# A change to a kernel

A Trainium2 kernel in raw Bass. Each change is traced through the code before it is run; then its result is given, and at the end why.

## The inputs

From the reference program:

~~~python
D_MODEL = 1024
BATCH = 1
SEQ = 2048
DEPTH = 2
CHUNK = 64
D_MIX = D_MODEL
N_GROUPS = 4
GROUP_W = D_MIX // N_GROUPS
HEAD_DIM = 64
N_HEADS_G = GROUP_W // HEAD_DIM
FOX_BLOCK = 128
SWA_WINDOW = 128
SWA_CHUNKS = SWA_WINDOW // CHUNK
SWA_KV_HEADS = 2
KV_W = SWA_KV_HEADS * HEAD_DIM
RWKV_LORA = 64
RWKV_PRE = 3 * GROUP_W + 2 * RWKV_LORA
CONV_WIDTH = 3
ROPE_THETA = 10000.0
EPS = 1e-6
RWKV_LN_EPS = 64e-5
IN_COLS = (GROUP_W, GROUP_W, GROUP_W, N_HEADS_G, GROUP_W,
           RWKV_PRE, GROUP_W,
           GROUP_W, KV_W, KV_W, GROUP_W,
           GROUP_W, GROUP_W, GROUP_W, GROUP_W)
D_IN = 3 * GROUP_W + N_HEADS_G + GROUP_W + RWKV_PRE + GROUP_W + GROUP_W + 2 * KV_W + GROUP_W + 4 * GROUP_W
kernel_name = "hybrid_fox_rwkv7_swa_shortconv_trunk"
_drawn_inputs = setup_inputs
def setup_inputs(seed: int = 0) -> dict:
    key = jax.random.key(seed)
    ks = jax.random.split(key, 24)
    f32 = jnp.float32
    L = DEPTH
    def nrm(k, shape, scale):
        return jax.random.normal(k, shape, f32) * scale
    return {
        "x": nrm(ks[0], (BATCH, SEQ, D_MODEL), 1.0),
        "norm_g": 1.0 + nrm(ks[1], (L, D_MODEL), 0.02),
        "w_in": nrm(ks[2], (L, D_MODEL, D_IN), D_MODEL ** -0.5),
        "fox_b_f": 2.0 + nrm(ks[3], (L, N_HEADS_G), 0.5),
        "fox_q_norm": 1.0 + nrm(ks[4], (L, HEAD_DIM), 0.02),
        "fox_k_norm": 1.0 + nrm(ks[5], (L, HEAD_DIM), 0.02),
        "rwkv_mu": jax.random.uniform(ks[6], (L, RWKV_PRE), f32),
        "rwkv_w0": -3.0 + nrm(ks[7], (L, GROUP_W), 0.5),
        "rwkv_w_up": nrm(ks[8], (L, RWKV_LORA, GROUP_W), 0.1 * RWKV_LORA ** -0.5),
        "rwkv_a0": nrm(ks[9], (L, GROUP_W), 0.1),
        "rwkv_a_up": nrm(ks[10], (L, RWKV_LORA, GROUP_W), 0.5 * RWKV_LORA ** -0.5),
        "rwkv_k_k": 0.85 + nrm(ks[11], (L, GROUP_W), 0.05),
        "rwkv_k_a": 1.0 + nrm(ks[12], (L, GROUP_W), 0.05),
        "rwkv_r_k": nrm(ks[13], (L, N_HEADS_G, HEAD_DIM), 0.1),
        "rwkv_ln_g": 1.0 + nrm(ks[14], (L, GROUP_W), 0.02),
        "rwkv_ln_b": nrm(ks[15], (L, GROUP_W), 0.02),
        "swa_sinks": nrm(ks[16], (L, N_HEADS_G), 0.5),
        "swa_q_norm": 1.0 + nrm(ks[17], (L, HEAD_DIM), 0.02),
        "swa_k_norm": 1.0 + nrm(ks[18], (L, HEAD_DIM), 0.02),
        "conv_w": nrm(ks[19], (L, CONV_WIDTH, GROUP_W), CONV_WIDTH ** -0.5),
        "w_out": nrm(ks[20], (L, D_MIX, D_MODEL), D_MIX ** -0.5),
    }
def setup_inputs(seed=0):
    import zlib
    import numpy as np
    out = dict(_drawn_inputs(seed))
    spreads = {}
    factors = {'fox_q_norm': 8.0,
     'fox_k_norm': 8.0,
     'rwkv_w_up': 8.0,
     'rwkv_a0': 3.029,
     'rwkv_k_k': 4.39,
     'rwkv_ln_g': 7.222,
     'rwkv_ln_b': 6.724,
     'swa_sinks': 8.0,
     'swa_q_norm': 8.0,
     'swa_k_norm': 8.0}
    for name, (base, spread) in spreads.items():
        noise = np.random.default_rng([zlib.crc32(name.encode()), seed]).standard_normal(out[name].shape)
        drawn = base * np.exp(spread * noise) if base else spread * noise
        out[name] = __import__('jax').numpy.asarray(drawn.astype(out[name].dtype))
    for name, factor in factors.items():
        out[name] = (out[name] * factor).astype(out[name].dtype)
    return out
~~~

## The kernel

This version passes the check below. Parts that the changes do not touch are left out, as marked.

~~~python
import concourse.bass as bass
from concourse import mybir
from contextlib import ExitStack
import numpy as np
F32 = mybir.dt.float32
F32R = mybir.dt.float32r
BF16 = mybir.dt.bfloat16
ALU = mybir.AluOpType
ACT = mybir.ActivationFunctionType
AX = mybir.AxisListType
L, T, DM = 2, 2048, 1024
GW, HD, NH = 256, 64, 4
DIN = 3972
KC = DM // 128
TB = 512
# ... lines 16 to 18 left out
CH = 64
# ... lines 20 to 23 left out
C_GN, C_CW, C_SINK, C_BF, NPAR = 29, 36, 42, 46, 47
# ... lines 25 to 29 left out
class Phase:
# ... lines 31 to 37 left out
    def sb(self, n, shape, dt=F32):
        return self.ctx.enter_context(self.nc.sbuf_tensor(f"{self.name}_{n}", shape, dt))
    def ps(self, n, shape, dt=F32):
        return self.ctx.enter_context(self.nc.psum_tensor(f"{self.name}_{n}", shape, dt))
    def sem(self, n):
        self.sems.append(self.nc.alloc_semaphore(f"{self.name}_{n}"))
# ... lines 44 to 47 left out
class Projector:
# ... lines 49 to 68 left out
    def act_split(self, act, q, m=128):
# ... lines 70 to 73 left out
        self.nc.scalar.activation(self.w_hi[q][:, :, 0:m], self.raw[:, :, 0:m], ACT.Copy).then_inc(self.whi_rdy, 1)
# ... lines 75 to 79 left out
    def pe_tile(self, pe, q, m=128, par=None, frees=0):
        M = self.nc.tensor.matmul
# ... lines 82 to 107 left out
    def sp_store(self, sp, r, b, m=128, par=None):
# ... lines 109 to 112 left out
def phase_project(nc, l, x, w_in, par, consts, projT, h_hi, h_lo):
    with ExitStack() as ctx:
        P = Phase(nc, ctx, f"pj{l}")
        two = range(2)
        pars, ident = P.sb("pars", [128, NPAR]), P.sb("ident", [128, 128])
        NX, NG, BT = 4, 3, TB // 128
# ... lines 119 to 125 left out
        names = ("c_in", "c_rdy", "z_st", "r_rdy", "x_rdy", "pt_rdy", "hg_rdy", "hi_rdy", "lo_rdy")
# ... lines 127 to 139 left out
        def _(sp):
# ... lines 141 to 145 left out
            sp.dma_start(ident[:], consts[:, 0:128]).then_inc(s["c_in"], 16)
# ... lines 147 to 169 left out
        def _(act):
            A = nc.scalar.activation
# ... lines 172 to 176 left out
            for t in range(NT + 2):
                if t < NT:
                    act.wait_ge(x_in[t % NX], 16 * (t // NX + 1))
                    A(sq[:], xb[t % NX][:], ACT.Square, accum_out=ms[:, t:t + 1])
                    act.drain()
                    A(rst[:, t:t + 1], ms[:, t:t + 1], ACT.Ln, bias=eps[:], scale=1.0 / DM)
                    act.drain()
                    A(rst[:, t:t + 1], rst[:, t:t + 1], ACT.Exp, scale=-0.5).then_inc(s["r_rdy"], 1)
                if t > 1:
                    act.wait_ge(s["hg_rdy"], t - 1)
                    A(h_hi[:, :, (t - 2) * 128:(t - 1) * 128], hg[(t - 2) % NG][:], ACT.Copy).then_inc(s["hi_rdy"], 1)
# ... lines 188 to 212 left out
        def _(pe):
            pe.wait_ge(s["c_in"], 32)
            def turn(t):
                pe.wait_ge(s["x_rdy"], t + 1)
                if t > 1:
                    pe.wait_ge(s["hg_rdy"], t - 1)
                for k in range(KC):
                    ins = nc.tensor.transpose(pt[t % 2][:, k, :], xb[t % NX][:, k * 128:(k + 1) * 128], ident[:])
# ... lines 221 to 238 left out
        def _(v):
# ... lines 240 to 245 left out
            for t in range(NT + 3):
                if t < NT:
                    v.wait_ge(s["r_rdy"], t + 1)
                    V.tensor_scalar(xb[t % NX][:], xb[t % NX][:], rst[:, t:t + 1], None, ALU.mult).then_inc(s["x_rdy"], 1)
# ... lines 250 to 265 left out
assert sum(n for _, n in PREP_FILL) == sum(n for _, n in SCAN_FILL) == 3 * KC * NB
def units_done(plan, stage):
    unit, before = 3 * KC, 0
# ... lines 269 to 272 left out
def phase_rwkv_prep(nc, l, projT, par, lora, consts, rw, pend, w_in, h_hi, h_lo):
    with ExitStack() as ctx:
        P = Phase(nc, ctx, f"rp{l}")
        two = range(2)
# ... lines 277 to 402 left out
        def _(act):
            A = nc.scalar.activation
            C = nc.scalar.copy
# ... lines 406 to 409 left out
            def body(i, q, row, follows):
# ... lines 411 to 414 left out
                A(th, xs[0:64, 6, :], ACT.Tanh).then_inc(s["th_rdy"], 1)
# ... lines 416 to 418 left out
                for p in two:
                    A(lw[:, p, :], pw[:, p, :], ACT.Tanh, bias=half[:, C_W0 + p:C_W0 + p + 1], scale=0.5)
                for p in two:
                    ins = A(ta2[:, p, :], pa[:, p, :], ACT.Tanh, bias=half[:, C_A0 + p:C_A0 + p + 1], scale=0.5)
# ... lines 423 to 426 left out
                A(pi[:], cum[:], ACT.Exp, scale=-1.0)
                A(pq[:], cmp_[:], ACT.Exp)
                A(pp[:], cum[:], ACT.Exp).then_inc(s["exp_rdy"], 1)
                act.wait_ge(s["mx_rdy"], 1)
                act.sem_inc(s["mx_rdy"], -1)
                A(nrm, nrm, ACT.Ln)
                act.drain()
                A(nrm, nrm, ACT.Exp, scale=-0.5).then_inc(s["nrm_rdy"], 1)
# ... lines 435 to 446 left out
        def _(pe):
            M = nc.tensor.matmul
# ... lines 449 to 476 left out
def phase_rwkv_scan(nc, l, rw, pend, consts, masks, mixT, w_in, projT, h_hi, h_lo):
    with ExitStack() as ctx:
        P = Phase(nc, ctx, f"rs{l}")
        two = range(2)
        half = [slice(0, 64), slice(64, 128)]
        ident = P.sb("ident", [128, 128])
# ... lines 483 to 515 left out
        def _(sp):
            sp.dma_start(ident[:], consts[:, 0:128]).then_inc(s["c_in"], 16)
# ... lines 518 to 548 left out
        def _(pe):
            pe.wait_ge(s["c_in"], 112)
            pe.wait_ge(s["i_ok"], 1)
            M, Tr = nc.tensor.matmul, nc.tensor.transpose
# ... lines 553 to 563 left out
            def body(t, row, e):
# ... lines 565 to 573 left out
                for j in range(4):
                    for p in two:
                        ins = Tr(bk[:, 3 + j // 2, (2 * (j % 2) + p) * 128:(2 * (j % 2) + p + 1) * 128], nat[e][:, j, p, :], ident[:])
# ... lines 577 to 616 left out
                for c, rdy, done, f in ((0, "s2_d", "s_m", "c0"), (1, "s_d", "s2_m", "c1")):
# ... lines 618 to 627 left out
                    ins.then_inc(s[done], 1)
                    fill(f)
                take(pe, s["yn_d"])
                for p in two:
                    ins = Tr(bk[:, 3, p * 128:(p + 1) * 128], yq[:, 2 * p:2 * p + 2, :], ident[:])
# ... lines 633 to 636 left out
        def _(v):
# ... lines 638 to 647 left out
            def body(t, row, e):
# ... lines 649 to 687 left out
                V.tensor_reduce(ym[:, :, 0], yt[:], AX.X, ALU.add)
                v.drain()
                V.scalar_tensor_tensor(yc[:], ym[:].to_broadcast([128, NH, 64]), -1.0 / HD, yt[:], ALU.mult, ALU.add)
# ... lines 691 to 693 left out
                V.tensor_reduce(yv[:, :, 0], yq[:], AX.X, ALU.add)
                v.drain()
                V.tensor_scalar(yv[:], yv[:], 1.0 / HD, LN_EPS, ALU.mult, ALU.add)
# ... lines 697 to 702 left out
        def _(act):
# ... lines 704 to 707 left out
            C, A = nc.scalar.copy, nc.scalar.activation
# ... lines 709 to 712 left out
            def body(t, nxt, e):
# ... lines 714 to 753 left out
                A(yv[:], yv[:], ACT.Ln)
                act.drain()
                A(yv[:], yv[:], ACT.Exp, scale=-0.5)
# ... lines 757 to 767 left out
def phase_head_norm(nc, l, projT, par, consts, rope, fa):
    with ExitStack() as ctx:
        P = Phase(nc, ctx, f"hn{l}")
        tiles = [(r * 128, False) for r in range(4)] + [(R_SQ + r * 128, True) for r in range(3)]
        NX, NR = len(tiles), 2 * len(tiles)
# ... lines 773 to 775 left out
        gather, spread = P.sb("gather", [128, NX, NR]), P.sb("spread", [NR, NX, 128])
# ... lines 777 to 780 left out
        rs, sw = P.sb("rs", [NR, T]), P.sb("sw", [128, T])
# ... lines 782 to 789 left out
        def _(sp):
# ... lines 791 to 793 left out
            sp.dma_start(spread[:], consts[0:NR, C_SPREAD:NCONST].rearrange("p (j c) -> p j c", j=NX)).then_inc(s["c_in"], 16)
# ... lines 795 to 808 left out
        def _(act):
            A = nc.scalar.activation
            for j in range(NX):
# ... lines 812 to 815 left out
                A(sq[j % 2][:], x[j][:], ACT.Square).then_inc(sq_rdy[j % 2], 1)
                if j == 1:
                    act.wait_ge(s["z_rdy"], 1)
                    act.sem_inc(s["z_rdy"], -1)
                    A(g[:], g[:], ACT.Exp, scale=-1.0)
                    act.drain()
                    A(g[:], g[:], ACT.Ln, bias=1.0).then_inc(s["e_rdy"], 1)
            act.wait_ge(s["cum_rdy"], 1)
            act.sem_inc(s["cum_rdy"], -1)
            A(F4[:, 0, :].bitcast(F32R), g[:], ACT.Copy, scale=-1.0).then_inc(s["fhi_rdy"], 1)
            act.wait_ge(s["v_rdy"], 1)
            act.sem_inc(s["v_rdy"], -1)
            A(rs[:], rs[:], ACT.Ln)
            act.drain()
            A(rs[:], rs[:], ACT.Exp, scale=-0.5).then_inc(s["r_rdy"], 1)
        @block.tensor
        def _(pe):
            M = nc.tensor.matmul
            for q in range(2):
                pe.sem_inc(sq_free[q], 1)
            pe.wait_ge(s["c_in"], 64)
            for j in range(NX):
                pe.wait_ge(sq_rdy[j % 2], 1)
                pe.sem_inc(sq_rdy[j % 2], -1)
                for c in range(0, T, TB):
                    ins = M(bk[0][0:NR, c:c + TB], gather[:, j, :], sq[j % 2][:, c:c + TB], start=(j == 0), stop=(j == NX - 1))
                ins.then_inc(sq_free[j % 2], 1)
            pe.drain().then_inc(s["ss_rdy"], 1)
            pe.wait_ge(s["r_rdy"], 1)
            pe.sem_inc(s["r_rdy"], -1)
            for n, (j, turn) in enumerate(steps):
                pe.wait_ge(s["bk_free"], 1)
                pe.sem_inc(s["bk_free"], -1)
                for c in range(0, T, TB):
                    if turn:
                        ins = M(bk[n % 2][:, c:c + TB], perm[:], x[j][:, c:c + TB], start=True, stop=True)
                    else:
                        ins = M(bk[n % 2][:, c:c + TB], spread[:, j, :], rs[:, c:c + TB], start=True, stop=True)
                ins.then_inc(s["bk_rdy"], 1)
        @block.vector
        def _(v):
            V = nc.vector
            v.wait_ge(s["f_in"], 16)
            v.sem_inc(s["f_in"], -16)
            v.wait_ge(s["c_in"], 64)
            V.tensor_scalar(f[:], f[:], pars[0:4, C_BF:C_BF + 1], None, ALU.add)
            v.drain()
            V.scalar_tensor_tensor(g[:], f[:], -1.0, f[:], ALU.mult, ALU.max).then_inc(s["z_rdy"], 1)
            V.tensor_copy(gsc[:], pars[:, C_GN:C_GN + 7])
            v.drain()
            for c in (0, 4):
                V.tensor_scalar(gsc[:, c:c + 2], gsc[:, c:c + 2], HD ** -0.5, None, ALU.mult)
            V.memset(one[:], 1.0)
            V.memset(F4[:, 2:4, :], 1.0)
            v.wait_ge(s["e_rdy"], 1)
            v.sem_inc(s["e_rdy"], -1)
            V.scalar_tensor_tensor(f[:], f[:], 0.0, g[:], ALU.min, ALU.subtract)
            v.drain()
            V.tensor_tensor_scan(g[:], one[:], f[:], 0.0, ALU.mult, ALU.add).then_inc(s["cum_rdy"], 1)
            v.wait_ge(s["fhi_rdy"], 1)
            v.sem_inc(s["fhi_rdy"], -1)
            V.scalar_tensor_tensor(F4[:, 1, :], g[:], -1.0, F4[:, 0, :], ALU.mult, ALU.subtract).then_inc(s["F_rdy"], 1)
            v.wait_ge(s["ss_rdy"], 1)
            v.sem_inc(s["ss_rdy"], -1)
            V.tensor_scalar(rs[:], bk[0][0:NR, :], 1.0 / HD, EPS, ALU.mult, ALU.add).then_inc(s["v_rdy"], 1)
            v.drain().then_inc(s["bk_free"], 2)
            for n, (j, turn) in enumerate(steps):
                v.wait_ge(s["bk_rdy"], 1)
                v.sem_inc(s["bk_rdy"], -1)
                if turn:
                    if j == 4:
                        v.wait_ge(s["rope_in"], 16)
                        v.sem_inc(s["rope_in"], -16)
                    v.drain()
                    V.tensor_tensor(sw[:], bk[n % 2][:], cs[:, 1, :], ALU.mult).then_inc(s["bk_free"], 1)
                    V.tensor_tensor(x[j][:], x[j][:], cs[:, 0, :], ALU.mult)
                    v.drain()
                    V.tensor_tensor(x[j][:], x[j][:], sw[:], ALU.add).then_inc(s["o_rdy"], 1)
                else:
                    V.scalar_tensor_tensor(x[j][:], x[j][:], gsc[:, j:j + 1], bk[n % 2][:], ALU.mult, ALU.mult).then_inc(s["bk_free"], 1)
                    if not tiles[j][1]:
                        v.drain().then_inc(s["o_rdy"], 1)
def phase_fox(nc, l, projT, fa, consts, mixT):
    with ExitStack() as ctx:
        P = Phase(nc, ctx, f"fx{l}")
        two = range(2)
        NQ, QT = T // TB, TB // 128
        NR = 2 * NQ
        KX = HD + 3
        ident, cm = P.sb("ident", [128, 128]), P.sb("cm", [128, 128])
        identb, cmb = P.sb("identb", [128, 128], BF16), P.sb("cmb", [128, 128], BF16)
        ones = P.sb("ones", [128, HD])
        rq, rk = ([P.sb(f"{n}{h}", [HD, 2, TB]) for h in two] for n in ("rq", "rk"))
        rv = P.sb("rv", [128, 2, TB])
# ... lines 910 to 920 stand in the diff
        ST = [P.ps(f"ST{h}", [128, TB]) for h in two]
        O, LT = P.ps("O", [128, TB]), P.ps("LT", [128, TB])
        names = ("c_in", "c_rdy", "a_split", "d_split", "p_split", "s_rdy", "m_rdy", "x_rdy",
                 "lt_rdy", "lt_free", "l_rdy", "v_rdy", "t_rdy", "p_rdy", "pv_done", "add_d", "add_p", "rl_rdy", "o_free", "rl_free", "yo_rdy")
        s = {n: P.sem(n) for n in names}
        raw_in, v_in, yo_st = ([P.sem(f"{n}{b}") for b in two] for n in ("raw_in", "v_in", "yo_st"))
        block = ctx.enter_context(nc.Block())
        stat = [[(t, c) for t in range(QT * Q, QT * Q + QT) for c in range(Q + 1)] for Q in range(NQ)]
        keys = [QT * Q + QT for Q in range(NQ)]
# ... lines 930 to 959 stand in the diff
            R, j = tiles[n]
            return R % NQ > 0 and j % 2 == 1
        adds_p = [sum(by_pool(i) for i in range(n + 1)) for n in range(len(tiles))]
        adds_d = [n + 1 - adds_p[n] for n in range(len(tiles))]
        @block.sync
        def _(sp):
            sp.dma_start(ident[:], consts[:, 0:128]).then_inc(s["c_in"], 16)
            sp.dma_start(cm[:], consts[:, 1024:1152]).then_inc(s["c_in"], 16)
            def store(R):
                p, Q = R // NQ, R % NQ
                sp.wait_ge(s["yo_rdy"], R + 1)
                sp.dma_start(mixT[2 * p * HD:2 * p * HD + 128, Q * TB:(Q + 1) * TB], yo[:, R % 2]).then_inc(yo_st[R % 2], 16)
            for R in range(NR):
                p, b = R // NQ, R % NQ
                cols, tok = slice(b * TB, (b + 1) * TB), slice(PAD + b * TB, PAD + (b + 1) * TB)
                if R > 1:
                    sp.wait_ge(s["a_split"], R - 1)
                    sp.wait_ge(s["d_split"], R - 1)
                    sp.wait_ge(s["p_split"], R - 1)
                for h in two:
                    r = (2 * p + h) * HD
                    sp.dma_start(rq[h][:, R % 2], projT[R_FQ + r:R_FQ + r + HD, tok]).then_inc(raw_in[R % 2], 16)
# ... lines 982 to 988 stand in the diff
            for R in range(NR - 4, NR):
                store(R)
            for q in two:
                sp.wait_ge(yo_st[q], 16 * NQ)
        @block.gpsimd
        def _(pool):
            G = nc.gpsimd
            G.memset(ones[:], 1.0)
            G.memset(LS[:], 1.0)
            pool.drain()
            for p in two:
                for h in two:
                    G.tensor_copy(Q2[p][h][HD:KX, :], LS[HD:KX, 0, 0:1].to_broadcast([KX - HD, T]))
            pool.drain().then_inc(s["c_rdy"], 1)
            nt = 0
            for k, R, x in order:
                p, Q = R // NQ, R % NQ
                if k == "r":
                    pool.wait_ge(raw_in[R % 2], 96 * (R // 2 + 1))
                    pool.drain()
                    for h in two:
                        ins = G.tensor_copy(Q1[p][h][HD:128, Q * TB:(Q + 1) * TB], rq[h][:, R % 2])
                    ins.then_inc(s["p_split"], 1)
                if k == "m":
                    if by_pool(nt):
                        lo = max(0, x - QT * Q) * 128
                        pool.wait_ge(s["p_rdy"], 2 * (nt + 1))
# ... lines 1016 to 1022 stand in the diff
                    nt += 1
        @block.tensor
        def _(pe):
            M, Tr = nc.tensor.matmul, nc.tensor.transpose
            pe.wait_ge(s["c_in"], 32)
            pe.wait_ge(s["c_rdy"], 2)
            ns = nt = 0
            late = None
            def values(R, j, i):
                p, Q = R // NQ, R % NQ
                lo = max(0, j - QT * Q) * 128
                pe.wait_ge(s["p_rdy"], 2 * (i + 1))
                if j == 0 and R > 0:
                    pe.wait_ge(s["o_free"], R)
                for h in two:
                    ins = M(O[64 * h:64 * h + 64, lo:TB], vs[p][:, j, 64 * h:64 * h + 64], prob[i % NP][:, h, lo:TB], start=(j == 0), stop=(j == keys[Q] - 1))
                ins.then_inc(s["pv_done"], 1)
            for k, R, x in order:
# ... lines 1041 to 1048 stand in the diff
                if k == "s":
                    t, c = stat[Q][x]
                    w = width(t, c)
                    if x == 0:
                        pe.wait_ge(s["a_split"], R + 1)
                        pe.wait_ge(raw_in[R % 2], 96 * (R // 2 + 1))
                    if ns > 1:
                        pe.wait_ge(s["m_rdy"], ns - 1)
                    for h in two:
                        ins = M(SS[ns % 2][:, h, 0:w], Q2[p][h][0:HD + 2, t * 128:(t + 1) * 128], K2[p][h][0:HD + 2, c * TB:c * TB + w], start=True, stop=(c < Q))
                        if c == Q:
                            ins = M(SS[ns % 2][:, h, w - 128:w], identb[:], cmb[:], start=False, stop=True)
                    ins.then_inc(s["s_rdy"], 1)
# ... lines 1062 to 1072 stand in the diff
                    if x == 0:
                        pe.wait_ge(s["d_split"], R + 1)
                        pe.wait_ge(s["p_split"], R + 1)
                        pe.wait_ge(s["l_rdy"], R + 1)
                        pe.wait_ge(s["v_rdy"], R + 1)
                    for h in two:
                        if nt > 0:
                            pe.wait_ge(s["p_rdy"], 2 * nt - 1 + h)
                        o, a, b = ST[h][:, lo:TB], slice(x * 128, (x + 1) * 128), slice(Q * TB + lo, (Q + 1) * TB)
                        M(o, K1[p][h][:, a], Q1[p][h][:, b], start=True, stop=False)
                        ins = M(o, K2[p][h][:, a], Q2[p][h][:, b], start=False, stop=not diag)
                        if diag:
                            ins = M(ST[h][:, lo:lo + 128], cmb[:], identb[:], start=False, stop=True)
                        ins.then_inc(s["t_rdy"], 1)
                    if late is not None:
                        values(*late)
                    late = (R, x, nt)
                    nt += 1
                if k == "o" and R == NR - 1:
                    values(*late)
                if k == "u":
                    n = last[R] - 1
# ... lines 1095 to 1101 stand in the diff
                        for h in two:
                            ins = M(LT[64 * h:64 * h + 64, :], ones[:], sump[R % 2][:, h, :], start=False, stop=True)
                    ins.then_inc(s["lt_rdy"], 1)
        @block.vector
        def _(v):
            V = nc.vector
            v.wait_ge(s["c_in"], 32)
            V.tensor_copy(identb[:], ident[:])
            V.tensor_copy(cmb[:], cm[:])
            v.drain().then_inc(s["c_rdy"], 1)
            ns = nt = 0
            late = None
            def add(R, j, i):
                if by_pool(i):
                    return
                Q = R % NQ
                lo = max(0, j - QT * Q) * 128
# ... lines 1119 to 1125 stand in the diff
                    V.tensor_tensor(sumd[R % 2][:, :, lo:TB], sumd[R % 2][:, :, lo:TB], prob[i % NP][:, :, lo:TB], ALU.add).then_inc(s["add_d"], 1)
            for k, R, x in order:
                p, Q = R // NQ, R % NQ
                if k == "r":
                    c = slice(Q * TB, (Q + 1) * TB)
                    v.wait_ge(s["a_split"], R + 1)
                    for h in two:
                        V.tensor_tensor(Q1[p][h][0:HD, c], rq[h][:, R % 2], Q2[p][h][0:HD, c].bitcast(F32), ALU.subtract)
# ... lines 1134 to 1140 stand in the diff
                    t, c = stat[Q][x]
                    v.wait_ge(s["s_rdy"], ns + 1)
                    V.tensor_reduce(nm[p][:, :, t, c:c + 1], SS[ns % 2][:, :, 0:width(t, c)], AX.X, ALU.max, negate=True).then_inc(s["m_rdy"], 1)
# ... lines 1144 to 1152 stand in the diff
                    late = (R, x, nt)
                    nt += 1
# ... lines 1155 to 1167 stand in the diff
        def _(act):
            A = nc.scalar.activation
            nc.scalar.preload_act_table_set("natural_log_exp_and_others")
# ... lines 1171 to 1177 stand in the diff
                act.drain()
                A(rl[:], rl[:], ACT.Exp, scale=-1.0).then_inc(s["rl_rdy"], 1)
            for k, R, x in order:
                p, Q = R // NQ, R % NQ
                c = slice(Q * TB, (Q + 1) * TB)
                if k == "r":
                    act.wait_ge(raw_in[R % 2], 96 * (R // 2 + 1))
                    if R == 0:
                        act.wait_ge(s["c_rdy"], 2)
                    for h in two:
                        A(Q2[p][h][0:HD, c], rq[h][:, R % 2], ACT.Copy)
                        A(K2[p][h][0:HD, c], rk[h][:, R % 2], ACT.Copy)
                    for h in two:
# ... lines 1191 to 1200 stand in the diff
                        act.wait_ge(s["pv_done"], nt - NP + 1)
                        act.wait_ge(s["add_d"], adds_d[nt - NP])
                        if adds_p[nt - NP]:
                            act.wait_ge(s["add_p"], adds_p[nt - NP])
                    for h in two:
                        act.wait_ge(s["t_rdy"], 2 * nt + 1 + h)
                        A(prob[nt % NP][:, h, lo:TB], ST[h][:, lo:TB], ACT.Exp).then_inc(s["p_rdy"], 1)
                    nt += 1
                if k == "u":
                    inverse(R)
def phase_swa_out(nc, l, projT, rw, par, consts, mixT, w_out, source, target):
    with ExitStack() as ctx:
        P = Phase(nc, ctx, f"so{l}")
        two = range(2)
        half = [slice(0, 64), slice(64, 128)]
        GC = 4
        B = GC * CH
        N = T // B
        KO = (0, 1, 2, 3, 6, 7, 4, 5)
        PAIRS = KO[0::2]
        wo_hi, wo_lo = P.sb("wo_hi", [128, KC, DM], F32R), P.sb("wo_lo", [128, KC, DM], F32R)
        raw = [P.sb(f"raw{e}", [128, DM]) for e in two]
        ident, pars = P.sb("ident", [128, 128]), P.sb("pars", [128, NPAR])
        identb, none = P.sb("identb", [128, 128], BF16), P.sb("none", [128, CH], BF16)
        sink = P.sb("sink", [128, 2, 1])
        q = [P.sb(f"q{e}", [128, 2, B]) for e in two]
        k, v = ([P.sb(f"{n}{e}", [128, PAD + B]) for e in two] for n in ("k", "v"))
        va, pt = P.sb("va", [128, GC, 128]), P.sb("pt", [128, 2, GC, 128])
        pr = [P.sb(f"pr{e}", [128, 2, GC, 128]) for e in two]
        mx, es, ls = ([P.sb(f"{n}{e}", [128, 2, GC]) for e in two] for n in ("mx", "es", "ls"))
        y, g = ([P.sb(f"{n}{e}", [128, KC, B]) for e in two] for n in ("y", "g"))
        cv = [P.sb(f"cv{e}", [128, 3, 2, B + 2]) for e in two]
        bv = [P.sb(f"bv{e}", [128, 2, B]) for e in two]
        th = P.sb("th", [128, KC, B])
        m_hi, m_lo = ([P.sb(f"{n}{e}", [128, KC, B], F32R) for e in two] for n in ("m_hi", "m_lo"))
        NS = 4
        stage = [P.sb(f"stage{d}", [128, TB]) for d in range(NS)]
        S, PT = P.ps("S", [128, 2, GC, 128]), P.ps("PT", [128, 2, GC, 128])
        O, VT = P.ps("O", [128, GC, 2, CH]), P.ps("VT", [128, GC, 128])
        acc = [P.ps(f"acc{e}", [128, TB]) for e in two]
        names = ("c_in", "c_rdy", "s_rdy", "s_free", "x_rdy", "e_rdy", "l_rdy", "p_rdy", "t_rdy", "t_ev", "v_tr", "v_ev", "o_rdy", "o_ev",
                 "th_rdy", "g_rdy", "bv_rdy", "mix_rdy", "hi_rdy", "lo_rdy", "whi_rdy", "wlo_d", "wlo_p", "acc_rdy", "acc_free", "out_rdy")
        s = {n: P.sem(n) for n in names}
        a_in, g_in, y_in, cv_in, raw_in = ([P.sem(f"{n}{e}") for e in two] for n in ("a_in", "g_in", "y_in", "cv_in", "raw_in"))
        x_in, x_st = ([P.sem(f"{n}{d}") for d in range(NS)] for n in ("x_in", "x_st"))
        block = ctx.enter_context(nc.Block())
        periods = range(-1, N)
        def by_pool(i):
            return i % 2 == 1
        @block.sync
        def _(sp):
            def load_attention(n):
                e = n % 2
                if n > 1:
                    sp.wait_ge(s["s_rdy"], n - 1)
                    sp.wait_ge(s["v_tr"], n - 1)
                sp.dma_start(k[e][:], projT[R_SK:R_SK + 128, n * B:n * B + PAD + B]).then_inc(a_in[e], 16)
                for h in two:
                    sp.dma_start(q[e][half[h]], projT[R_SQ + 128 * h:R_SQ + 128 * h + 128, PAD + n * B:PAD + (n + 1) * B].rearrange("(q c) t -> c q t", c=64)).then_inc(a_in[e], 16)
                sp.dma_start(v[e][:], projT[R_SV:R_SV + 128, n * B:n * B + PAD + B]).then_inc(a_in[e], 16)
            def load_rest(n):
                e, tok = n % 2, slice(n * B, (n + 1) * B)
                if n > 1:
                    sp.wait_ge(s["lo_rdy"], 4 * (n - 1))
                for i, r in enumerate((R_CB, R_CC, R_CX)):
                    sp.dma_start(cv[e][:, i], projT[r:r + GW, n * B + PAD - 2:(n + 1) * B + PAD].rearrange("(k p) t -> p k t", p=128)).then_inc(cv_in[e], 16)
                for i, r in ((0, R_FG), (2, R_RG), (6, R_CG)):
                    sp.dma_start(g[e][:, i:i + 2, :], projT[r:r + GW, PAD + n * B:PAD + (n + 1) * B].rearrange("(k p) t -> p k t", p=128)).then_inc(g_in[e], 16)
                for h in two:
                    sp.dma_start(g[e][half[h], 4:6, :], projT[R_SG + 128 * h:R_SG + 128 * h + 128, PAD + n * B:PAD + (n + 1) * B].rearrange("(q c) t -> c q t", c=64)).then_inc(g_in[e], 16)
                sp.dma_start(y[e][:, 0:4, :], mixT[0:512, tok].rearrange("(k p) t -> p k t", p=128)).then_inc(y_in[e], 16)
                sp.dma_start(bv[e][:], rw[5 * GW:6 * GW, tok].rearrange("(k p) t -> p k t", p=128)).then_inc(y_in[e], 16)
            def part(x, n, d):
                return x[n * B + d // 2 * 128:n * B + (d // 2 + 1) * 128, d % 2 * TB:(d % 2 + 1) * TB]
            def load_x(n, d):
                if n > 0:
                    sp.wait_ge(x_st[d], 16 * n)
                sp.dma_start(stage[d][:], part(source, n, d)).then_inc(x_in[d], 16)
            def store(n, d):
                sp.wait_ge(s["out_rdy"], NS * n + d + 1)
                sp.dma_start(part(target, n, d), stage[d][:]).then_inc(x_st[d], 16)
            sp.dma_start(ident[:], consts[:, 0:128]).then_inc(s["c_in"], 16)
# ... lines 1283 to 1305 left out
        def _(act):
            A, C = nc.scalar.activation, nc.scalar.copy
# ... lines 1308 to 1320 left out
            def split(i):
                got[i % 2] += 32 if KO[i] in (4, 5) else 16
                act.wait_ge(raw_in[i % 2], got[i % 2])
                A(wo_hi[:, KO[i], :], raw[i % 2][:], ACT.Copy).then_inc(s["whi_rdy"], 1)
            def exps(n):
                e = n % 2
                act.wait_ge(s["x_rdy"], n + 1)
                A(pr[e][:], pr[e][:], ACT.Exp)
                A(es[e][:], es[e][:], ACT.Exp)
                act.drain().then_inc(s["e_rdy"], 1)
            def rounded(n, i):
# ... lines 1332 to 1335 left out
                A(m_hi[n % 2][:, c:c + 2, :], y[n % 2][:, c:c + 2, :], ACT.Copy).then_inc(s["hi_rdy"], 1)
# ... lines 1337 to 1340 left out
            for n in periods:
                m = n + 1
                if m < N:
# ... lines 1344 to 1347 left out
                    A(th[:], g[e][:], ACT.Tanh, scale=0.5).then_inc(s["th_rdy"], 1)
                    act.wait_ge(y_in[e], 32 * (m // 2 + 1))
                    for p in two:
                        ins = A(bv[e][:, p, :], bv[e][:, p, :], ACT.Identity, bias=pars[:, C_LB + p:C_LB + p + 1])
# ... lines 1352 to 1369 left out
                    C(y[e][:, 4:6, :].rearrange("p q (n t) -> p n q t", t=CH), O[:]).then_inc(s["o_ev"], 1)
# ... lines 1371 to 1409 left out
        def _(pe):
            M, Tr = nc.tensor.matmul, nc.tensor.transpose
# ... lines 1412 to 1427 left out
            def turns(n):
# ... lines 1429 to 1431 left out
                for i in range(GC):
                    for h in two:
                        ins = Tr(PT[:, h, i, :], pr[n % 2][:, h, i, :], ident[:])
# ... lines 1435 to 1437 left out
                for i in range(GC):
                    ins = Tr(VT[:, i, :], v[n % 2][:, i * CH:i * CH + 128], ident[:])
                ins.then_inc(s["v_tr"], 1)
            def values(n):
# ... lines 1442 to 1445 left out
                for i in range(GC):
                    for h in two:
                        ins = M(O[half[h], i], va[:, i, half[h]], pt[:, h, i, :], start=True, stop=True)
# ... lines 1449 to 1465 left out
            for n in periods:
                if n >= 0:
                    product(n, 0)
                if n + 1 < N:
                    turns(n + 1)
# ... lines 1471 to 1481 left out
        def _(ve):
            V = nc.vector
            ve.wait_ge(s["c_in"], 32)
            V.tensor_copy(identb[:], ident[:])
# ... lines 1486 to 1490 left out
            def maxima(n):
                e = n % 2
                ve.wait_ge(s["s_rdy"], n + 1)
                V.tensor_reduce(mx[e][:], S[:], AX.X, ALU.max)
# ... lines 1495 to 1501 left out
                ve.drain().then_inc(s["x_rdy"], 1)
            def sums(n):
# ... lines 1504 to 1507 left out
                V.tensor_reduce(ls[e][:], pr[e][:], AX.X, ALU.add)
# ... lines 1509 to 1582 left out
def hybrid_trunk(nc, x, w_in, w_out, par, lora, consts, masks, rope, out, layers=L, debug=None):
    def dram(n, shape):
        return nc.dram_tensor(n, shape, F32, kind="ExternalOutput" if debug else "Internal").ap()
# ... lines 1586 to 1597 left out
def constants():
# ... lines 1599 to 1614 left out
    turned = lambda a, b: np.concatenate([np.concatenate([a, b], 1), np.concatenate([b, a], 1)], 0)
    m = [twice(low & same_(16), low & same_(32) & ~same_(16), low & ~same_(32)), turned(up & same_(16), upi), turned(up, upi), twice(np.eye(64))]
# ... lines 1617 to 1621 left out
    half = HD // 2
# ... lines 1623 to 1640 left out
def kernel(**inputs):
# ... lines 1642 to 1651 left out
    args = [nc.dram_tensor(n, v.shape, F32, kind="ExternalInput").ap() for n, v in feeds.items()]
    args.append(nc.dram_tensor("out", (T, DM), F32, kind="ExternalOutput").ap())
# ... lines 1654 to 1656 left out
~~~

## The check

Each version is built for the chip and then run in the instruction-level simulator with its race detector on. The run must end, and the outputs must be finite and agree with the reference within bounds. A version can fail by a data race, a semaphore race, a deadlock, NaN or inf, wrong values, a read of memory that it has not written, or a refusal by the build. The simulator fills memory that was never written with NaN and refuses most reads of bytes that still belong to an earlier tile.

## Change 1, to the kernel above

~~~diff
--- before.py
+++ after.py
@@ -910,11 +910,11 @@
         Q1, K1 = ([[P.sb(f"{n}{p}{h}", [128, T], F32R) for h in two] for p in two] for n in ("qa", "ka"))
         Q2, K2 = ([[P.sb(f"{n}{p}{h}", [KX, T], F32R) for h in two] for p in two] for n in ("qb", "kb"))
         vs = [P.sb(f"vs{p}", [128, NT, 128]) for p in two]
-        NP = 3
+        NP = 4
         prob = [P.sb(f"prob{q}", [128, 2, TB]) for q in range(NP)]
         sumd, sump = ([P.sb(f"{n}{e}", [128, 2, TB]) for e in two] for n in ("sumd", "sump"))
         nm = [P.sb(f"nm{p}", [128, 2, NT, NQ]) for p in two]
-        LS = P.sb("LS", [128, 2 * QT, KX])
+        LS = P.sb("LS", [128, QT, KX])
         rl = P.sb("rl", [128, TB])
         yo = P.sb("yo", [128, 2, TB])
         SS = [P.ps(f"SS{q}", [128, 2, TB]) for q in two]
@@ -930,30 +930,45 @@
         def width(t, c):
             return min(TB, (t + 1) * 128 - c * TB)
         def plan():
-            order = [("r", 0, 0), ("v", 0, 0)] + [("s", 0, n) for n in range(len(stat[0]))] + [("x", 0, 0), ("r", 1, 0), ("l", 0, 0)]
+            beside = []
             for R in range(NR):
-                beside = []
-                if R + 1 < NR:
-                    beside = [("v", R + 1, 0)] + [("s", R + 1, n) for n in range(len(stat[(R + 1) % NQ]))] + [("x", R + 1, 0)]
-                n = keys[R % NQ]
-                for j in range(n):
+                beside += [("r", R, 0), ("v", R, 0)] + [("s", R, n) for n in range(len(stat[R % NQ]))] + [("x", R, 0)]
+            turns, order, done, ns, nm = [], [], 0, 0, 0
+            total = sum(len(stat[R % NQ]) for R in range(NR))
+            def ahead(goal):
+                nonlocal done, ns
+                while done < len(beside) and (ns < goal or beside[done][0] == "x"):
+                    order.append(beside[done])
+                    ns += beside[done][0] == "s"
+                    if beside[done][0] == "x":
+                        turns.append((nm + 1, ("l", beside[done][1], 0)))
+                    done += 1
+            def turned(now):
+                while turns and turns[0][0] <= now:
+                    order.append(turns.pop(0)[1])
+            ahead(len(stat[0]))
+            turned(1)
+            ahead(len(stat[0]) + 3)
+            for R in range(NR):
+                for j in range(keys[R % NQ]):
+                    turned(nm)
                     order.append(("m", R, j))
-                    if R > 0 and j == 1:
+                    nm += 1
+                    if R > 0 and j == 0:
                         order.append(("o", R - 1, 0))
-                    if R > 0 and j == 3:
+                    if R > 0 and j == 2:
                         order.append(("u", R - 1, 0))
-                    if j == 1 and R + 2 < NR:
-                        order.append(("r", R + 2, 0))
-                    if j < n - 2:
-                        order.extend(beside[len(beside) * j // (n - 2):len(beside) * (j + 1) // (n - 2)])
-                    if j == n - 2 and R + 1 < NR:
-                        order.append(("l", R + 1, 0))
+                    goal = len(stat[0]) + 3 + min(nm, 24) * 3 // 2 + max(0, nm - 24) * 19 // 20
+                    for r in range(1, NR):
+                        if nm >= sum(keys[i % NQ] for i in range(r)) - 2:
+                            goal = max(goal, sum(len(stat[i % NQ]) for i in range(r + 1)))
+                    ahead(min(total, goal))
             return order + [("o", NR - 1, 0), ("u", NR - 1, 0)]
         order = plan()
         lt_n = {}
         for k, R, x in order:
-            for h in (two if k == "l" else (0,) if k in "vu" else ()):
-                lt_n[k, R, h] = len(lt_n) + 1
+            if k in "lvu":
+                lt_n[k, R] = len(lt_n) + 1
         tiles = [(R, j) for R in range(NR) for j in range(keys[R % NQ])]
         last = [sum(keys[r % NQ] for r in range(R + 1)) for R in range(NR)]
         def by_pool(n):
@@ -982,7 +997,7 @@
                     sp.dma_start(rk[h][:, R % 2], projT[R_FK + r:R_FK + r + HD, tok]).then_inc(raw_in[R % 2], 16)
                     sp.dma_start(K2[p][h][HD:KX, cols].bitcast(F32), fa[4 * (2 * p + h):4 * (2 * p + h) + 3, cols]).then_inc(raw_in[R % 2], 16)
                 if R > 1:
-                    sp.wait_ge(s["lt_rdy"], lt_n["v", R - 2, 0])
+                    sp.wait_ge(s["lt_rdy"], lt_n["v", R - 2])
                 sp.dma_start(rv[:, R % 2], projT[R_FV + 2 * p * HD:R_FV + 2 * p * HD + 128, tok]).then_inc(v_in[R % 2], 16)
                 if R > 3:
                     store(R - 4)
@@ -1016,7 +1031,7 @@
                         pool.drain()
                         if x == 1:
                             if R > 2:
-                                pool.wait_ge(s["lt_rdy"], lt_n["u", R - 2, 0])
+                                pool.wait_ge(s["lt_rdy"], lt_n["u", R - 2])
                             G.tensor_copy(sump[R % 2][:], prob[nt % NP][:]).then_inc(s["add_p"], 1)
                         else:
                             G.tensor_tensor(sump[R % 2][:, :, lo:TB], sump[R % 2][:, :, lo:TB], prob[nt % NP][:, :, lo:TB], ALU.add).then_inc(s["add_p"], 1)
@@ -1041,8 +1056,8 @@
                 p, Q = R // NQ, R % NQ
                 if k == "v":
                     pe.wait_ge(v_in[R % 2], 16 * (R // 2 + 1))
-                    if lt_n[k, R, 0] > 1:
-                        pe.wait_ge(s["lt_free"], lt_n[k, R, 0] - 1)
+                    if lt_n[k, R] > 1:
+                        pe.wait_ge(s["lt_free"], lt_n[k, R] - 1)
                     for j in range(QT):
                         ins = Tr(LT[:, j * 128:(j + 1) * 128], rv[:, R % 2, j * 128:(j + 1) * 128], ident[:])
                     ins.then_inc(s["lt_rdy"], 1)
@@ -1062,11 +1077,10 @@
                     ns += 1
                 if k == "l":
                     pe.wait_ge(s["x_rdy"], R + 1)
-                    for h in two:
-                        pe.wait_ge(s["lt_free"], lt_n[k, R, h] - 1)
-                        for j in range(QT):
-                            ins = Tr(LT[0:KX, j * 128:(j + 1) * 128], LS[:, QT * h + j, :], ident[:])
-                        ins.then_inc(s["lt_rdy"], 1)
+                    pe.wait_ge(s["lt_free"], lt_n[k, R] - 1)
+                    for j in range(QT):
+                        ins = Tr(LT[0:KX, j * 128:(j + 1) * 128], LS[:, j, :], ident[:])
+                    ins.then_inc(s["lt_rdy"], 1)
                 if k == "m":
                     lo = max(0, x - QT * Q) * 128
                     diag = x >= QT * Q
@@ -1095,7 +1109,7 @@
                     pe.wait_ge(s["add_d"], adds_d[n])
                     if Q > 0:
                         pe.wait_ge(s["add_p"], adds_p[n])
-                    pe.wait_ge(s["lt_free"], lt_n[k, R, 0] - 1)
+                    pe.wait_ge(s["lt_free"], lt_n[k, R] - 1)
                     for h in two:
                         ins = M(LT[64 * h:64 * h + 64, :], ones[:], sumd[R % 2][:, h, :], start=True, stop=(Q == 0))
                     if Q > 0:
@@ -1119,7 +1133,7 @@
                 v.wait_ge(s["p_rdy"], 2 * (i + 1))
                 if j == 0:
                     if R > 1:
-                        v.wait_ge(s["lt_rdy"], lt_n["u", R - 2, 0])
+                        v.wait_ge(s["lt_rdy"], lt_n["u", R - 2])
                     V.tensor_copy(sumd[R % 2][:], prob[i % NP][:]).then_inc(s["add_d"], 1)
                 else:
                     v.drain()
@@ -1134,7 +1148,7 @@
                         ins = V.tensor_tensor(K1[p][h][HD:128, c], rk[h][:, R % 2], K2[p][h][0:HD, c].bitcast(F32), ALU.subtract)
                     ins.then_inc(s["d_split"], 1)
                 if k == "v":
-                    v.wait_ge(s["lt_rdy"], lt_n[k, R, 0])
+                    v.wait_ge(s["lt_rdy"], lt_n[k, R])
                     V.tensor_copy(vs[p][:, QT * Q:QT * Q + QT, :], LT[:].rearrange("p (j c) -> p j c", j=QT)).then_inc(s["lt_free"], 1)
                     v.drain().then_inc(s["v_rdy"], 1)
                 if k == "s":
@@ -1144,9 +1158,12 @@
                     ns += 1
                 if k == "x":
                     if R > 0:
-                        v.wait_ge(s["lt_rdy"], lt_n["l", R - 1, 1])
+                        v.wait_ge(s["lt_rdy"], lt_n["l", R - 1])
                     v.drain()
-                    V.tensor_reduce(LS[:, :, HD + 2:KX].rearrange("p (h t) o -> p h (t o)", h=2), nm[p][:, :, QT * Q:QT * Q + QT, 0:Q + 1], AX.X, ALU.min).then_inc(s["x_rdy"], 1)
+                    for h in two:
+                        a = (HD + 2, HD // 2 + 2)[h]
+                        ins = V.tensor_reduce(LS[:, :, a:a + 1].rearrange("p t o -> p (t o)"), nm[p][:, h, QT * Q:QT * Q + QT, 0:Q + 1], AX.X, ALU.min)
+                    ins.then_inc(s["x_rdy"], 1)
                 if k == "m":
                     if late is not None:
                         add(*late)
@@ -1155,13 +1172,9 @@
                 if k == "o":
                     if R == NR - 1:
                         add(*late)
-                    v.wait_ge(s["pv_done"], last[R])
-                    if R > 1:
-                        v.wait_ge(yo_st[R % 2], 16 * (R // 2))
-                    V.tensor_copy(yo[:, R % 2], O[:]).then_inc(s["o_free"], 1)
                 if k == "u":
                     v.wait_ge(s["rl_rdy"], R + 1)
-                    v.drain()
+                    v.wait_ge(s["o_free"], R + 1)
                     V.tensor_tensor(yo[:, R % 2], yo[:, R % 2], rl[:], ALU.mult).then_inc(s["rl_free"], 1)
                     v.drain().then_inc(s["yo_rdy"], 1)
         @block.scalar
@@ -1171,7 +1184,7 @@
             nt = 0
             late = None
             def inverse(R):
-                act.wait_ge(s["lt_rdy"], lt_n["u", R, 0])
+                act.wait_ge(s["lt_rdy"], lt_n["u", R])
                 if R > 0:
                     act.wait_ge(s["rl_free"], R)
                 A(rl[:], LT[:], ACT.Ln).then_inc(s["lt_free"], 1)
@@ -1191,10 +1204,17 @@
                         A(K1[p][h][0:HD, c], rk[h][:, R % 2], ACT.Copy)
                     act.drain().then_inc(s["a_split"], 1)
                 if k == "l":
+                    act.wait_ge(s["lt_rdy"], lt_n[k, R])
                     for h in two:
-                        act.wait_ge(s["lt_rdy"], lt_n[k, R, h])
-                        A(Q2[p][h][HD:KX, c], LT[HD:KX, :], ACT.Copy).then_inc(s["lt_free"], 1)
+                        a = (HD, HD // 2)[h]
+                        ins = A(Q2[p][h][HD:KX, c], LT[a:a + 3, :], ACT.Copy)
+                    ins.then_inc(s["lt_free"], 1)
                     act.drain().then_inc(s["l_rdy"], 1)
+                if k == "o":
+                    act.wait_ge(s["pv_done"], last[R])
+                    if R > 1:
+                        act.wait_ge(yo_st[R % 2], 16 * (R // 2))
+                    A(yo[:, R % 2], O[:], ACT.Copy).then_inc(s["o_free"], 1)
                 if k == "m":
                     lo = max(0, x - QT * Q) * 128
                     if nt >= NP:
~~~

### Trace

1. Hunks in order.
- `NP` 3 to 4: one more `prob` slot. `LS` shrinks to `[128, QT, KX]` = [128, 4, 67].
- `plan()` rewritten: one global `beside` list of r, v, s, x; "l" queued by `turns`; "o" at j == 0, "u" at j == 2.
- `lt_n` keyed by (k, R), one count per l, v, u.
- SP, Pool, PE "v", PE "u", DVE, ACT `inverse`: key renamed.
- PE "l": four transposes, one `lt_rdy`.
- DVE "x": two reduces, into columns 66 and 34 of `LS`.
- "o" copy of `O` moves from DVE to ACT; DVE "u" waits on `o_free` in place of a drain.
- ACT "l": reads `LT[64:67]` and `LT[32:35]`, one `lt_free`.

2. Space. `prob` adds 2·512·4 = 4096 B, `LS` drops 4·67·4 = 1072 B; net 3024 B per partition. Totals: Q1, K1, Q2, K2 16·8192 = 131072; `vs` 16384 (NT = 16); `prob` 16384; `sumd`, `sump` 16384; `nm` 1024; `LS` 1072; `rl` 2048; `yo` 4096; `rq`, `rk` 16384; `rv` 4096; `ident`, `cm` 1024; `identb`, `cmb` 512; `ones` 256. Sum 210736 B, against about 208 KiB = 212992 B in the Trainium skill, "SBUF — State Buffer". About 2,100 B remain. Whether `h_hi`, `h_lo` are still held lies in lines left out; by the printed lines it fits.

3. Order by hand. `len(stat)` = 4, 8, 12, 16 per Q, total 80; `keys` = 4, 8, 12, 16; cumulative ns after round R: 4, 12, 24, 40, 44, 52, 64, 80. `ahead(4)`: r0 v0 s0×4 x0, turn (1, l0). `turned(1)`: l0. `ahead(7)`: r1 v1 s1×3. m(0,0): nm = 1, goal 8. m(0,1): nm = 2 ≥ 4−2, goal 12, x1, turn (3, l1). m(0,2): goal 12, nothing, since the next item is r2 and ns = 12. l1, m(0,3): nm = 4, goal 13: r2 v2 s2. m(1,0), o0, goal 14; m(1,1); m(1,2), u0. At nm = 10 goal 24, x2, l2 at nm 11, before m(2,0) at nm 12. Goal 7 + 18 = 25 at nm 12: r3 v3. nm = 22: goal 40, x3, l3 at 23. nm = 23: goal 41: r4 v4. nm = 24: goal 43; nm = 26: 44, x4, l4 at 27. nm = 27: goal 45, r5. Goal 52 at nm 34 (43+9): x5, l5 at 35; r6 at nm 35 (53). Goal 64 needs 21: nm−24 = 23 gives 21, nm = 47: x6, l6 at 48; nm = 48 gives 65: r7. Forced at nm 62: 80; x7, l7 at 63, before m(7,0) at nm 64. Every l(R) precedes m(R,0), every x(R) follows l(R−1).

4. Does SP deadlock on `store(R - 4)` while loads run ahead? After loading R = 4 it waits on `yo_rdy` 1 (u0, early). After 5 it waits u1 (m(2,2), nm 15); r6 is at nm 35. After 6 it waits u2 (m(3,2), nm 27); r7 is at nm 48. After 7, store(3) waits u3 at nm 43. "o" of R waits `yo_st` for store(R−2): o2 (nm 25) needs store(0), issued after the load of round 4, which needs splits of round 2 and v2, all earlier. o3 (nm 41) needs store(1) after load 5; o5 needs store(3) after load 7, which needs r5, v5. o6, o7 need store(4), store(5), waiting u4, u5. All targets lie earlier in `order`; no cycle.

5. `LT` handover. Each of l, v, u gives one `lt_rdy` from PE and one `lt_free` (ACT for l and u, DVE for v). PE waits `lt_n - 1` before writing, so only one user is outstanding and the count is unambiguous. In "l" the second Copy carries `lt_free`; both are ACT reads in a strict FIFO queue. Sequence v0=1, l0=2, v1=3, l1=4, v2=5, u0=6 matches waits.

6. `LS` and the l read. Who writes column 34? DVE "x" for h = 1; columns 32, 33, 64, 65 hold the 1.0 of `G.memset(LS[:], 1.0)`. The transpose puts columns on partitions 0..66 of `LT`; h = 1 reads 32..34 = (1, 1, −max), h = 0 reads 64..66, the same layout as before. Both start at a quadrant boundary. The PE tile writes `LT[0:KX]` as before, so all read partitions are written. The ACT copy goes from partition 32 to partition 64; the Trainium skill does not say whether such a shift is allowed on ScalarE; the unchanged Pool copy `Q1[p][h][HD:128]` from `rq` shifts 0 to 64 and the operand rule asks that partitions come from dim 0, which holds. WAR on `LS`: x(R) waits `lt_n["l", R - 1]`, attached to the last transpose. The Pool's read of `LS[HD:KX, 0, 0:1]` touches column 0 only; the memset reaches DVE through `c_rdy`, PE and `s_rdy`. `x_rdy` sits on the second of two reduces with disjoint outputs; DVE's queue is in order.

7. `values` against "o". With "o" now after m(R+1,0): values(R,last) is issued by PE inside m(R+1,0) as `late`, so `pv_done` reaches `last[R]`. PE m(R+1,0) waits `p_rdy` of the tile before and gives `t_rdy`; ACT does its Exp, then waits `pv_done`. PE m(R+1,1) waits `p_rdy` 2nt−1+h (given before "o"), then values(R+1,0) waits `o_free` R+1, given by ACT's copy. No cycle, and `O` is not overwritten before the copy ends. For R = 7 PE issues `values(*late)` at "o".

8. `yo`. ACT writes `yo[:, R % 2]` after `yo_st` 16·(R//2), which follows `yo_rdy`, which follows DVE's multiply and drain of R−2. DVE "u" waits `o_free` R+1 and `rl_rdy`. `yo_st[e]` has one store in flight per parity at each wait: store(R) needs u(R), after o(R). Closed by those waits.

9. Sums. PE u(R) at m(R+1,2) waits `adds_d[n]`, n the last tile of R; DVE adds it late at m(R+1,0). add(R+2,0) waits u(R), earlier in order. Pool x == 1 waits u(R−2), earlier. `prob` slot nt % 4: ACT waits `pv_done` nt−3 and the adds of tile nt−4; all users index by NP, so the reuse is guarded.

10. Running further ahead across p. r4..r7 write Q/K of p = 1, separate tensors from p = 0; `nm[p]`, `vs[p]` likewise. Within one p, "r" writes block Q columns that running m rounds of lower Q do not read. `rq` slot reuse is guarded by the three split waits at R−1; K2 rows DMA go to fresh columns. The `raw_in` wait of 96·(R//2+1): load R+2 is issued only after splits of R, but PE waits `raw_in` at s(R,0): load R+2 needs only the splits of R, which themselves waited the full 96, so the value is already reached before new increments. PE also waits `a_split` R+1 first. `SS` alternates by ns with `m_rdy` ns−1, independent of order.

11. DVE drain removed at "u": its earlier purpose was the same-engine copy into `yo`, now replaced by the `o_free` semaphore. DVE add at j == 0 overwrites `sumd` after `lt_rdy` of u(R−2).

12. No fault found. The riskiest new access is ACT's copy of `O` into `yo` with PE about to restart `O`, closed by `pe.wait_ge(s["o_free"], R)` and the `yo_st` wait. Residual risks are the tight SBUF margin and the partition-shifted ACT copy. The forecast is a pass.

Verdict before the run: it passes the check (chance of passing: 80 in 100).

### Result

The version passed the check.

## Why change 1 passed

A near version deadlocked:

~~~text
DeadlockException: Deadlock detected!
simulate(): machine quiescent with 16 timeline(s) still parked — deadlock:
  core 0 I-12491: parked on SemWait { wait: SyncWait { sync_type: semaphore, id: 102, ant_name: Some("fx0_a_split"), wait_mode: sem_ge_imm, wait_value: Some(3), wait_reg: None }, receive_overhead_ns: 0 }
  core 0 I-12574: parked on SemWait { wait: SyncWait { sync_type: semaphore, id: 113, ant_name: Some("fx0_p_rdy"), wait_mode: sem_ge_imm, wait_value: Some(12), wait_reg: None }, receive_overhead_ns: 8 }
[cut]
~~~

From that version to this one:

~~~diff
--- before.py
+++ after.py
@@ -949,5 +949,5 @@
             ahead(len(stat[0]))
             turned(1)
-            ahead(len(stat[0]) + 2)
+            ahead(len(stat[0]) + 3)
             for R in range(NR):
                 for j in range(keys[R % NQ]):
@@ -959,7 +959,9 @@
                     if R > 0 and j == 2:
                         order.append(("u", R - 1, 0))
-                    if j < keys[R % NQ] - 1:
-                        lead = min(nm, 24) * 3 // 2 + max(0, nm - 24) * 19 // 20
-                        ahead(min(total, len(stat[0]) + 2 + lead))
+                    goal = len(stat[0]) + 3 + min(nm, 24) * 3 // 2 + max(0, nm - 24) * 19 // 20
+                    for r in range(1, NR):
+                        if nm >= sum(keys[i % NQ] for i in range(r)) - 2:
+                            goal = max(goal, sum(len(stat[i % NQ]) for i in range(r + 1)))
+                    ahead(min(total, goal))
             return order + [("o", NR - 1, 0), ("u", NR - 1, 0)]
         order = plan()
~~~

The rule comes from the code: PE, ACT, DVE and Pool each walk `order` in sequence, and at `x == 0` PE runs `pe.wait_ge(s["l_rdy"], R + 1)`. ACT gives `l_rdy` only after PE's own "l" transposes, so l(R) must stand before m(R,0). The line that keeps it so is `goal = max(goal, ...)` under `nm >= sum(keys[...]) - 2`. At nm = 2 it lifts the goal from 10 to 12, so x1 is placed and l1 is queued for nm = 3, ahead of m(1,0).

The near version has no such line. `len(stat[0]) + 2 + lead` gives goals 7, 9 and 10 at nm = 1, 2, 3, and `j < keys[R % NQ] - 1` skips nm = 4. Round 1 needs 12, so m(1,0) precedes x1 and l1. PE then waits for `l_rdy` 2 ahead of its own transposes; the printed part of the message does not show that wait.

Both printed waits fit. ACT stalls on `t_rdy` at m(1,0) and never reaches r2, so `a_split` stays at 2: I-12491 is likely SP's `sp.wait_ge(s["a_split"], R - 1)` at R = 4. I-12574 is likely Pool's `2 * (nt + 1)` = 12 at nt = 5, tile (1,1).

Without the forcing loop, l2 would also be queued too late, for nm = 13 (not run).

The trace in hindsight. One sentence of step 9 is false: DVE adds the last tile of R late at m(R+1,0) only for R = 0 and 4. For Q > 0 that tile has odd j, so `by_pool` holds, DVE's `add` returns at once and Pool adds it at its own "m" step, which PE's wait on `adds_p[n]` covers. The verdict does not depend on it. Step 3 decided it: it unrolled `plan()`, applied the forced goal at nm = 2, 10 and 62, and found every l(R) before m(R,0). Step 12 named the `O` copy as the riskiest access; the near version shows the placement of "l" was the place that actually broke.

Step 2 rested on NT = 16, which is not printed, and on left-out lines for `h_hi`, `h_lo`; the build settles that 210736 B fits. Step 6 supported ACT's copy from partition 32 to 64 with a Pool copy, which says nothing about ScalarE. The build and simulator accept it; the chip is not run.

To carry over. When a change regenerates a shared issue order that several engines walk in sequence, unroll it with real counts at each round boundary. Check that every item whose semaphore a step waits on, here "l" before `m(R, 0)`, stands earlier in the list.
